# Feed-forward down-projection: chunk order rotated, with the last chunk's hidden combinations split ahead of time and staged through DRAM

A Trainium2 kernel in Tile, reviewed for correctness before it was run.

## The reference

~~~python
import jax, jax.numpy as jnp
from jax import lax
import numpy as np
D_MODEL = 1024
BATCH = 1
SEQ = 2048
DEPTH = 1
N_MEM = 256
HEAD_DIM = 64
N_GMLP_GROUPS = 6
N_FOX_HEADS = 6
N_MEM_HEADS = 4
D_GMLP = N_GMLP_GROUPS * HEAD_DIM
D_FOX = N_FOX_HEADS * HEAD_DIM
D_MEMQ = N_MEM_HEADS * HEAD_DIM
D_MIX = D_GMLP + D_FOX + D_MEMQ
D_IN = 2 * D_GMLP + 3 * D_FOX + N_FOX_HEADS + D_MEMQ
CHUNK = 128
Q_BLOCK = 128
D_FF = 4 * D_MODEL
RMS_EPS = 1e-6
NEG_INF = -1e30
kernel_name = "hybrid_gmlp_fox_memxattn_block"
def rmsnorm(x, g):
    xf = x.astype(jnp.float32)
    y = xf * lax.rsqrt(jnp.mean(jnp.square(xf), axis=-1, keepdims=True) + RMS_EPS)
    return (y * g.astype(jnp.float32)).astype(x.dtype)
def gmlp_spatial_gating(u, v, w_s, b_s, v_norm_g):
    B, S, _ = u.shape
    n_chunks = S // CHUNK
    u = jax.nn.gelu(u)
    v = jax.nn.gelu(v).reshape(B, S, N_GMLP_GROUPS, HEAD_DIM)
    v = rmsnorm(v, v_norm_g.reshape(N_GMLP_GROUPS, HEAD_DIM))
    v = v.reshape(B, n_chunks, CHUNK, N_GMLP_GROUPS, HEAD_DIM)
    w_causal = jnp.tril(w_s)
    mixed = jnp.einsum('gts,bcsgd->bctgd', w_causal, v)
    mixed = mixed + b_s.T[None, None, :, :, None].astype(mixed.dtype)
    return u * mixed.reshape(B, S, D_GMLP)
def forgetting_attention(q, k, v, log_f):
    B, S, H, dh = q.shape
    scale = dh ** -0.5
    c = jnp.cumsum(log_f, axis=1).transpose(0, 2, 1)
    q = q.transpose(0, 2, 1, 3)
    k = k.transpose(0, 2, 1, 3)
    v = v.transpose(0, 2, 1, 3)
    outs = []
    for i in range(S // Q_BLOCK):
        start, end = i * Q_BLOCK, (i + 1) * Q_BLOCK
        qb = q[:, :, start:end]
        kb = k[:, :, :end]
        vb = v[:, :, :end]
        s = jnp.einsum('bhtd,bhsd->bhts', qb, kb).astype(jnp.float32) * scale
        s = s + c[:, :, start:end, None] - c[:, :, None, :end]
        mask = jnp.arange(end)[None, :] <= jnp.arange(start, end)[:, None]
        s = jnp.where(mask, s, NEG_INF)
        p = jax.nn.softmax(s, axis=-1).astype(vb.dtype)
        outs.append(jnp.einsum('bhts,bhsd->bthd', p, vb))
    o = jnp.concatenate(outs, axis=1)
    return o.reshape(B, S, H * dh)
def memory_cross_attention(qm, mem_n, w_kv):
    B, S, _ = qm.shape
    M = mem_n.shape[1]
    km, vm = jnp.split(mem_n @ w_kv, 2, axis=-1)
    q = qm.reshape(B, S, N_MEM_HEADS, HEAD_DIM)
    km = km.reshape(B, M, N_MEM_HEADS, HEAD_DIM)
    vm = vm.reshape(B, M, N_MEM_HEADS, HEAD_DIM)
    s = jnp.einsum('bthd,bmhd->bhtm', q, km).astype(jnp.float32) * (HEAD_DIM ** -0.5)
    p = jax.nn.softmax(s, axis=-1).astype(vm.dtype)
    o = jnp.einsum('bhtm,bmhd->bthd', p, vm)
    return o.reshape(B, S, D_MEMQ)
def setup_inputs(seed: int = 0) -> dict:
    key = jax.random.key(seed)
    ks = jax.random.split(key, 17)
    f32 = jnp.float32
    def nrm(k, shape, scale):
        return jax.random.normal(k, shape, f32) * scale
    def gain(k, shape):
        return 1.0 + 0.05 * jax.random.normal(k, shape, f32)
    return {
        "x": jax.random.normal(ks[0], (BATCH, SEQ, D_MODEL), f32),
        "mem": jax.random.normal(ks[1], (BATCH, N_MEM, D_MODEL), f32),
        "norm_pre_mix": gain(ks[2], (DEPTH, D_MODEL)),
        "norm_post_mix": gain(ks[3], (DEPTH, D_MODEL)),
        "norm_pre_ffn": gain(ks[4], (DEPTH, D_MODEL)),
        "norm_post_ffn": gain(ks[5], (DEPTH, D_MODEL)),
        "norm_mem": gain(ks[6], (DEPTH, D_MODEL)),
        "w_in": nrm(ks[7], (DEPTH, D_MODEL, D_IN), D_MODEL ** -0.5),
        "b_forget": 3.0 + 0.5 * jax.random.normal(ks[8], (DEPTH, N_FOX_HEADS), f32),
        "gmlp_v_norm": gain(ks[9], (DEPTH, D_GMLP)),
        "gmlp_w_s": nrm(ks[10], (DEPTH, N_GMLP_GROUPS, CHUNK, CHUNK), CHUNK ** -0.5),
        "gmlp_b_s": 1.0 + 0.1 * jax.random.normal(ks[11], (DEPTH, N_GMLP_GROUPS, CHUNK), f32),
        "w_mem_kv": nrm(ks[12], (DEPTH, D_MODEL, 2 * D_MEMQ), D_MODEL ** -0.5),
        "w_out": nrm(ks[13], (DEPTH, D_MIX, D_MODEL), D_MIX ** -0.5),
        "w_ff1": nrm(ks[14], (DEPTH, D_MODEL, D_FF), D_MODEL ** -0.5),
        "w_ff2": nrm(ks[15], (DEPTH, D_FF, D_MODEL), D_FF ** -0.5),
    }
def reference(x, mem, norm_pre_mix, norm_post_mix, norm_pre_ffn, norm_post_ffn, norm_mem,
              w_in, b_forget, gmlp_v_norm, gmlp_w_s, gmlp_b_s, w_mem_kv, w_out, w_ff1, w_ff2):
    splits = np.cumsum([D_GMLP, D_GMLP, D_FOX, D_FOX, D_FOX, N_FOX_HEADS]).tolist()
    B, S, _ = x.shape
    for l in range(DEPTH):
        h = rmsnorm(x, norm_pre_mix[l])
        z = h @ w_in[l]
        g_u, g_v, f_q, f_k, f_v, f_gate, m_q = jnp.split(z, splits, axis=-1)
        out_a = gmlp_spatial_gating(g_u, g_v, gmlp_w_s[l], gmlp_b_s[l], gmlp_v_norm[l])
        log_f = jax.nn.log_sigmoid((f_gate + b_forget[l]).astype(jnp.float32))
        out_b = forgetting_attention(
            f_q.reshape(B, S, N_FOX_HEADS, HEAD_DIM),
            f_k.reshape(B, S, N_FOX_HEADS, HEAD_DIM),
            f_v.reshape(B, S, N_FOX_HEADS, HEAD_DIM),
            log_f)
        mem_n = rmsnorm(mem, norm_mem[l])
        out_c = memory_cross_attention(m_q, mem_n, w_mem_kv[l])
        y = jnp.concatenate([out_a, out_b, out_c], axis=-1) @ w_out[l]
        x = x + rmsnorm(y, norm_post_mix[l])
        h = rmsnorm(x, norm_pre_ffn[l])
        f = jnp.square(jax.nn.relu(h @ w_ff1[l])) @ w_ff2[l]
        x = x + rmsnorm(f, norm_post_ffn[l])
    return x
_drawn_inputs = setup_inputs
def setup_inputs(seed=0):
    import zlib
    import numpy as np
    out = dict(_drawn_inputs(seed))
    spreads = {}
    factors = {'norm_mem': 8.0, 'gmlp_v_norm': 18.278, 'b_forget': 32.616, 'gmlp_b_s': 6.304}
    for name, (base, spread) in spreads.items():
        noise = np.random.default_rng([zlib.crc32(name.encode()), seed]).standard_normal(out[name].shape)
        drawn = base * np.exp(spread * noise) if base else spread * noise
        out[name] = __import__('jax').numpy.asarray(drawn.astype(out[name].dtype))
    for name, factor in factors.items():
        out[name] = (out[name] * factor).astype(out[name].dtype)
    return out
~~~

## The kernel before

This version passed the check below.

Parts that the change does not touch are left out, as marked.

~~~python
import heapq
from contextlib import ExitStack
import concourse.bass as bass
import concourse.tile as tile
from concourse import mybir
from concourse._compat import with_exitstack
from concourse.masks import make_identity
F32 = mybir.dt.float32
F32R = mybir.dt.float32r
AF = mybir.ActivationFunctionType
ALU = mybir.AluOpType
AX = mybir.AxisListType
PSUM = bass.MemoryType.PSUM
P = 128
S = 2048
D = 1024
KT = D // P
NT = S // P
HD = 64
NH = 6
NG = 6
NMH = 4
NM = 256
DG = NG * HD
DF = NH * HD
DM = NMH * HD
DFF = 4 * D
EPS = 1e-6
BIG = 1e30
C_GU, C_GV, C_FQ, C_FK, C_FV = 0, DG, 2 * DG, 2 * DG + DF, 2 * DG + 2 * DF
C_MQ = 2 * DG + 3 * DF + NH
QB = 512
NQB = S // QB
SB = 1024
NSB = S // SB
def f32(ap):
    return ap.bitcast(F32)
class Op:
# ... lines 39 to 42 left out
class Plan:
    SEEN = {"PE": 0.21, "ACT": 0.18, "DVE": 0.18, "Pool": 0.18, "SP": 0.1}
    SAME = {"PE": 0.0, "ACT": 0.12, "DVE": 0.13, "Pool": 0.1, "SP": 0.0}
# ... lines 46 to 51 left out
    def run(self):
# ... lines 53 to 64 left out
        while True:
# ... lines 66 to 90 left out
            now = events[0][0]
            while events and events[0][0] <= now:
                _, kind, _, o = heapq.heappop(events)
                if kind == 0:
# ... lines 95 to 109 left out
def kernel_body(
    ctx: ExitStack,
    tc: tile.TileContext,
    x: bass.AP,
# ... lines 114 to 129 left out
):
# ... lines 131 to 133 left out
    def pool(name, bufs, space=bass.MemoryType.SB, side="left"):
        return tc.tile_pool(name=name, bufs=bufs, space=space, side=side, reuse_waits="tile")
    cp = ctx.enter_context(pool("const", 1))
    dp = ctx.enter_context(tc.tile_pool(name="scratch", bufs=1, space=bass.MemoryType.DRAM))
    ident = cp.tile([P, P], F32, name="ident")
    make_identity(nc, ident)
    eps_t = cp.tile([P, 1], F32, name="eps_t")
    nc.vector.memset(eps_t, EPS)
    def dram(name, shape, dt=F32):
        return dp.tile(shape, dt, name=name, tag=name)
    qhl = [[dram(f"q{w}_{p}", [P, S]) for p in range(3)] for w in ("hi", "lo")]
    khl = [[dram(f"k{w}_{p}", [P, S]) for p in range(3)] for w in ("hi", "lo")]
    mhl = [[dram(f"m{w}_{p}", [P, S]) for p in range(2)] for w in ("hi", "lo")]
    v_d = dram("v_d", [NT, P, NH, 2 * HD])
    c_d = dram("c_d", [NH, S], F32)
    r_d = dram("r_d", [NH + NMH, NQB, QB])
    ctx_d = [dram(f"ctx_{b}", [4, P, KT, P]) for b in range(NQB)]
    x1_d = dram("x1_d", [NT, P, D], F32)
    bq_d = [dram(f"bq{s}", [4, P, 4, KT // 2, P]) for s in range(NSB)]
    b_d = [{m: dram(f"b{s}_{m}", [P, 4, KT // 2, P]) for m in range(1, 8)} for s in range(NSB)]
    ws_d = {m: dram(f"ws_{m}", [KT // 2, P, 512]) for m in (7, 5, 6, 4)}
    vm_d = dram("vm_d", [P, 2, NMH, 2 * HD])
    km_d = [dram(f"km{w}", [2, P, NM]) for w in range(2)]
    hid_d = [
        [[dram(f"hid{s}_{c}_{n}", [P, 4, 512]) for n in range(2)] for c in range(DFF // (4 * P))] for s in range(NSB)
    ]
    def load(dst, src):
        nc.sync.dma_start(f32(dst), src)
    def store(dst, src):
        nc.gpsimd.dma_start(dst, f32(src))
    def split(hi, lo, src, scale=1.0, eng=None):
        a = nc.scalar.activation(hi, src, AF.Copy, scale=scale)
        if scale == 1.0:
            return a, (eng or nc.vector).tensor_tensor(out=lo, in0=src, in1=f32(hi), op=ALU.subtract)
        return a, nc.vector.scalar_tensor_tensor(
            out=lo, in0=src, scalar=scale, in1=f32(hi), op0=ALU.mult, op1=ALU.subtract
        )
    def mm3(acc, lh, ll, rh, rl, first, last, more=False):
        nc.tensor.matmul(acc, lh, rh, start=first, stop=False, skip_group_check=more)
        nc.tensor.matmul(acc, lh, rl, start=False, stop=False, skip_group_check=more)
        nc.tensor.matmul(acc, ll, rh, start=False, stop=last, skip_group_check=more)
    def rstd_of(pool, ss, n, name, bufs=None):
        r = pool.tile(list(ss.shape), F32, name=name, bufs=bufs)
# ... lines 177 to 179 left out
    def bcast_row(pool, ap, n, name, tag=None):
        t = pool.tile([P, n], F32, name=name, tag=tag or name, bufs=1)
        nc.sync.dma_start(t, ap.partition_broadcast(P))
        return t
    KH = KT // 2
    ORDER = (1, 7, 2, 6, 4, 5, 3)
    def combos(pl, src, nm, dst, q):
        (b11, b21), (b12, b22) = [(t[:, :KH, :], t[:, KH:, :]) for t in src]
        def tmp(m):
            return pl.tile([P, KH, P], F32, name=f"t{nm}_{m}", tag="t")
# ... lines 190 to 204 left out
    def combo_tiles(pools, name):
        return {
            m: [pl.tile([P, 4, KH, P], F32R, name=f"{name}{w}_{m}", tag=f"b{w}_{m}") for w in range(2)]
# ... lines 208 to 210 left out
    def block_tile(at, name, dt=F32R):
        return at[0].tile([P, 4, KH, P], dt, name=name, tag=at[1])
    def fill(nm, order, raws, lows, own, pieces):
        dst = {}
        for m in order:
# ... lines 216 to 218 left out
            dst[m] = [block_tile(own[m], f"{nm}0_{m}"), block_tile(lows[m], f"{nm}1_{m}")]
            for part, _, eng, after in pieces(m):
                with behind(*after):
                    split(part(dst[m][0]), part(dst[m][1]), part(raw), eng=eng)
        return dst
    loads, marks = {}, {}
    def behind(*ins):
        st = ExitStack()
        for i in ins:
            st.enter_context(tc.issue_after(i.ins))
        return st
    def column_weights(raws, sc, wp, nm, src, urgent, eng):
        n = 2 * P // len(src)
        for half, raw in enumerate(raws):
            for i, s in enumerate(src):
                s = s[half * KH * P : (half + 1) * KH * P, :]
                loads[nm] = nc.sync.dma_start(raw[:, :, i * n : (i + 1) * n], s.rearrange("(k p) c -> p k c", p=P))
        (a11, a21), (a12, a22) = [(raw[:, :, :P], raw[:, :, P:]) for raw in raws]
        sm = {m: sc.tile([P, KH, P], F32, name=f"s{nm}_{m}", tag="s") for m in (7, 5, 6, 3)}
        eng.tensor_tensor(out=sm[7], in0=a11, in1=a21, op=ALU.subtract)
        eng.tensor_tensor(out=sm[5], in0=a21, in1=a22, op=ALU.add)
        eng.tensor_tensor(out=sm[6], in0=sm[5], in1=a11, op=ALU.subtract)
        eng.tensor_tensor(out=sm[3], in0=a12, in1=sm[6], op=ALU.subtract)
        of = {1: a11, 7: sm[7], 2: a12, 6: sm[6], 4: a22, 5: sm[5], 3: sm[3]}
        w = {}
        def part(m):
            with tc.high_priority() if urgent else ExitStack():
                w[m] = [wp.tile([P, KH, P], F32R, name=f"w{p}_{nm}_{m}", tag=f"w1{p}") for p in range(2)]
                split(w[m][0], w[m][1], of[m])
        return w, part
    def columns(nm, weights, h, kp, cp, px, py, emit, before):
# ... lines 250 to 257 left out
        def kept(a, acc):
            t = kp.tile([P, 512], F32, name=f"k{a}_{nm}", tag="k")
            marks[nm, a] = nc.scalar.copy(t, acc)
            return t
        def added(eng, f, n, a, b):
            c = cp.tile([P, 512], F32, name=f"c{f}{n}_{nm}", tag="c")
            marks[nm, f, n] = eng.tensor_tensor(out=c, in0=a, in1=b, op=ALU.add)
            emit(f, n, c, c)
        fx, fy, fz = [p.tile([P, 512], F32, name=f"f{a}{nm}", tag=t) for a, (p, t) in zip("xyz", (px, py, px))]
# ... lines 267 to 292 left out
    gate = cp.tile([P, NH, NT], F32, name="gate")
    call = cp.tile([P, NH, NT], F32, name="c_all")
# ... lines 295 to 304 left out
    bf = cp.tile([P, NH], F32, name="bf")
    root = cp.tile([P, 1], F32, name="root")
    nc.scalar.activation(root, eps_t, AF.Sqrt)
    wv = []
    def row_weights(name):
        return [wp.tile([P, KT, n_v], F32R, name=f"{name}{w}", tag=f"wv{w}") for w in range(2)]
    def value_weights(xp):
        wvt = row_weights("wv")
        for k in range(KT):
            raw = xp.tile([P, n_v], F32, name=f"wvr{k}", tag="b")
# ... lines 315 to 318 left out
    def rows_stage(s, h):
        with ExitStack() as st:
# ... lines 321 to 325 left out
            gain = xa.tile([P, D], F32, name=f"gain_pre{s}")
            def norm(i, xt, junk, hn):
                ss = cp.tile([P, 1], F32, name=f"ss{i}", tag="ss", bufs=2)
                nc.scalar.activation(junk, xt.rearrange("p (m c) -> p m c", m=2), AF.Square, accum_out=ss)
                r = rstd_of(cp, ss, D, "r", 2)
                nc.vector.scalar_tensor_tensor(out=hn, in0=xt, scalar=r, in1=gain, op0=ALU.mult, op1=ALU.mult)
            def halves(m, hl, src):
                (nc.vector.tensor_copy if m in (5,) else nc.scalar.copy)(hl[0], src)
                (nc.gpsimd if m in (7, 6, 4, 5) else nc.vector).tensor_tensor(
                    out=hl[1], in0=src, in1=f32(hl[0]), op=ALU.subtract
                )
            def load_pair_of_tiles(q):
                tiles = (8 * s + q, 8 * s + q + 4)
                xt = [xp.tile([P, D], F32, name=f"xt{i}", tag="x") for i in tiles]
# ... lines 340 to 346 left out
                b = rp.tile([P, 4, KH, P], F32, name=f"hb{s}_{q}", tag="raw")
                own = [xc.tile([P, KH, P], F32R, name=f"b12{w}_{s}_{q}", tag=f"b12{w}") for w in range(2)]
                hl = {m: [t[:, q] for t in h[m]] for m in h}
                hl[0] = own
                for e, ms in enumerate(((1, 2), (0, 3))):
                    hn = (xd if e and s + q != 1 else xa).tile([P, D], F32, name=f"h{tiles[e]}", tag="h")
                    norm(tiles[e], xt[e], b[:, ms[0] : ms[1] + 1 : ms[1] - ms[0]].rearrange("p m k t -> p m (k t)"), hn)
                    for half, m in enumerate(ms):
                        pt = ps_c.tile([P, KH, P], F32, name=f"pt{s}_{q}_{m}", tag="c")
# ... lines 356 to 361 left out
                t1, t3, t2, t4 = [xb.tile([P, KH, P], F32, name=f"t{m}_{s}_{q}", tag="b") for m in (5, 7, 6, 4)]
# ... lines 363 to 371 left out
            def rows(tiles, hl):
                for i, ms in zip(tiles, ((1, 2), (0, 3))):
                    acc = ps_x.tile([P, 512], F32, name=f"va{i}", tag="x")
# ... lines 375 to 377 left out
                    vs = xv.tile([P, NH, 2, HD], F32R, name=f"vs{i}", tag="vs")
# ... lines 379 to 387 left out
    def forget_sums():
        g2 = gate.rearrange("p h i -> p (h i)")
        NGT = NH * NT
        room = rp.tile([P, 2 * D], F32, name="ls", tag="raw")
# ... lines 392 to 411 left out
        pc = ps_c.tile([P, 512], F32, name="pc", tag="c")
        nc.tensor.matmul(pc[:, :NGT], tri, e, start=True, stop=True)
        pq = ps_c.tile([P, 512], F32, name="pq", tag="c")
# ... lines 415 to 423 left out
        pct = ps_c.tile([P, 512], F32, name="pct", tag="c")
# ... lines 425 to 427 left out
    def out_sums(kk, sc):
        raw = rp.tile([P, 2, D], F32, name=f"wor{kk}", tag="raw")
# ... lines 430 to 433 left out
        sm = {m: sc.tile([P, 512], F32, name=f"wos{kk}_{m}", tag="s") for m in (7, 5, 6, 4)}
# ... lines 435 to 440 left out
    def memory_keys(w1p, cp_):
        mT = [t[:, :, :NM] for t in row_weights("mT")]
        mt = [xp.tile([P, D], F32, name=f"mt{i}", tag="x") for i in range(2)]
        for i in range(2):
            nc.sync.dma_start(mt[i], mem[i * P : (i + 1) * P, :])
        room = rp.tile([P, 2, D], F32, name="mh", tag="raw")
        gm, hm = room[:, 0], room[:, 1]
        nc.sync.dma_start(gm, norm_mem[0].partition_broadcast(P))
        for i in range(2):
            ss = cp.tile([P, 1], F32, name=f"mss{i}")
# ... lines 451 to 453 left out
            for c in range(2):
                pt = ps_c.tile([P, KH, P], F32, name=f"ptm{i}_{c}", tag="c")
# ... lines 456 to 459 left out
        for kv_ in range(2):
            acc = [ps_c.tile([P, 512], F32, name=f"mk{kv_}_{p}", tag="c") for p in range(2)]
            raw = rp.tile([P, KT, DM], F32, name=f"wmr{kv_}", tag="raw")
            nc.sync.dma_start(raw, w_mem_kv[:, kv_ * DM : (kv_ + 1) * DM].rearrange("(k p) c -> p k c", p=P))
            for k2 in range(KH):
                w = [w1p.tile([P, KH, P], F32R, name=f"wm{kv_}_{k2}_{w}", tag=f"w1{w}") for w in range(2)]
# ... lines 466 to 476 left out
            for p in range(2):
                if kv_ == 0:
                    hi, lo = [cp_.tile([P, 512], F32R, name=f"km{t}{p}", tag=t)[:, :NM] for t in ("oh", "ol")]
# ... lines 480 to 482 left out
                else:
                    vt = cp_.tile([P, 512], F32R, name=f"vm{p}", tag="oh").rearrange("p (h w d) -> p h w d", h=NMH, w=2)
# ... lines 485 to 487 left out
    def gating_weights(hl, rows):
        for k in rows:
            raw = xp.tile([P, D], F32, name=f"wur{k}", tag="x")[:, : 2 * DG]
            nc.sync.dma_start(raw, w_in[k * P : (k + 1) * P, : 2 * DG])
            split(*gating_row(hl, k), raw)
    def gating_row(hl, k):
        wg[k] = [t.rearrange("p k c -> p (k c)")[:, k % 4 * 2 * DG : (k % 4 + 1) * 2 * DG] for t in hl]
        return wg[k]
    def columns_stage(s, h):
        with ExitStack() as st:
# ... lines 498 to 504 left out
            for n, (ca, cb, *to) in enumerate(jobs):
                nm = f"c{s}_{n}"
                if n == 0:
                    raws = [xp.tile([P, D], F32, name=f"wr{i}{nm}", tag="x") for i in range(2)]
                    raws = [t.rearrange("p (k c) -> p k c", k=KH) for t in raws]
                else:
                    raw = rp.tile([P, KT, 2 * P], F32, name=f"wr{nm}", tag="raw")
# ... lines 512 to 516 left out
                def emit(f, tn, c, own, nm=nm, to=to):
                    scale, dst, p = to[3 * f : 3 * f + 3]
                    hi = cp_.tile([P, 512], F32R, name=f"oh{f}{tn}_{nm}", tag="oh")
                    lo = cp_.tile([P, 512], F32R, name=f"ol{f}{tn}_{nm}", tag="ol")
# ... lines 521 to 539 left out
    EARLY, LATE = ORDER[:4], ORDER[4:]
# ... lines 541 to 548 left out
    with ExitStack() as st:
# ... lines 550 to 558 left out
        cmask = ep.tile([P, P], F32, name="cmask", bufs=1)
# ... lines 560 to 563 left out
        mhalf = mp.tile([P, NG], F32, name="mhalf")
        nc.vector.memset(mhalf, -0.5)
        wub = [wu.tile([P, 4, 2 * DG], F32R, name=f"wub{w}") for w in range(2)]
        gating_weights(wub, range(4, 8 - 2))
        gvn = mp.tile([P, DG], F32, name="gvn")
        bsT = mp.tile([P, NG], F32, name="bsT")
        b6 = kv.tile([P, QB], F32, name="b6", tag="v")[:NG, :P]
        nc.sync.dma_start(b6, gmlp_b_s[0])
        gw = [mp.tile([P, NG, P], F32R, name=f"gw{w}") for w in range(2)]
        gws = gp.tile([P, NG, P], F32, name="gws", tag="gl")
# ... lines 574 to 583 left out
        def load_pair(name, tag, hi, lo, half, cols):
            r = slice(half * HD, (half + 1) * HD)
            n = cols.stop - cols.start
            t = kq.tile([P, n], F32R, name=name, tag=tag, bufs={"k": 4, "mk": 1}.get(tag, 2))
# ... lines 588 to 590 left out
        def context(u, kt, half, b, pv, recip, at):
            t = {}
            d = r_d[2 * (kt - 3) + half, b]
            def rload():
                t["r"] = ep.tile([HD, P, 4], F32, name=f"cr{u}", tag="cr", bufs=1)
                nc.sync.dma_start(t["r"].rearrange("c p a -> c (p a)"), d.partition_broadcast(HD))
            def copy():
                t["t"] = ep.tile([HD, 512], F32, name=f"ct{u}", tag="ct", bufs=2)
                nc.scalar.copy(t["t"], pv()[HD:P, :])
            def add():
                nc.vector.tensor_tensor(out=t["t"], in0=pv()[:HD, :], in1=t["t"], op=ALU.add)
            def scale():
# ... lines 603 to 614 left out
        def products(u, nk, first, source, values, vfree, pfree, deps, at):
            tiles = {}
            for j in range(nk):
# ... lines 618 to 620 left out
                def transpose(j=j, a0=a0):
                    pt = tiles["pt", j] = ps_p.tile([P, 512], F32, name=f"pt{u}_{j}", tag="pt")
                    for a in range(a0, 4):
                        nc.tensor.transpose(pt[:, a * P : (a + 1) * P], source(a, j), ident)
                def high(j=j, a0=a0):
                    hi = tiles["hi", j] = tp.tile([P, 512], F32R, name=f"ph{u}_{j}", tag="ph")
                    nc.scalar.copy(hi[:, a0 * P :], tiles["pt", j][:, a0 * P :])
                def low(j=j, a0=a0):
                    lo = tiles["lo", j] = tp.tile([P, 512], F32R, name=f"pl{u}_{j}", tag="pl")
# ... lines 630 to 636 left out
                def product(j=j, q0=q0):
                    if j == 0:
                        tiles["pv"] = ps_o.tile([P, 512], F32, name=f"pv{u}", tag="pv")
# ... lines 640 to 653 left out
        def forgetting(h, b, at, final, head):
# ... lines 655 to 659 left out
            def loads():
                t["q"] = [load_pair(f"q{w}_{u}", f"q{w}", qhl[w][p], qhl[w][p], half, blk) for w in range(2)]
                t["ri"] = ep.tile([P, 4], F32, name=f"ri{u}", tag="ri", bufs=4)
                t["rs"] = ep.tile([P, 4, b + 1], F32, name=f"rs{u}", tag="rs", bufs=4)
            ld = chain("ld", op("SP", 1.4, loads, [], at, takes=["q", "ri"], late=3.0 * (at > 0)))
            for c in range(b + 1):
                def block(c=c):
                    ks = slice(c * QB, (c + 1) * QB)
                    kk[c] = load_pair(f"k{h}_{c}", "k", khl[0][p], khl[1][p], half, ks)
                    cc[c] = kv.tile([P, QB], F32, name=f"cb{h}_{c}", tag="cb", bufs=4)
                    nc.sync.dma_start(cc[c], c_d[h, ks].partition_broadcast(P))
                    vv[c] = kv.tile([P, 4, 2 * HD], F32R, name=f"v{h}_{c}", tag="v")
# ... lines 672 to 675 left out
            for a in range(4):
                i = 4 * b + a
                qs = slice(a * P, (a + 1) * P)
                def masked(i=i, qs=qs):
                    t["cm", i] = ep.tile([P, P], F32, name=f"cm{h}_{i}", tag="cm", bufs=1)
                    nc.gpsimd.tensor_tensor(out=t["cm", i], in0=cc[b][:, qs], in1=cmask, op=ALU.add)
                cm = chain("cm", op("Pool", 0.417, masked, [ready[b]], at, takes=["cm"]))
                for c in range(b + 1):
# ... lines 684 to 686 left out
                    def scores(a=a, c=c, i=i, sn=sn, qs=qs):
                        sc = t["s", a, c] = ps_s.tile([P, 512], F32, name=f"s{h}_{i}_{c}", tag="s")
                        nc.tensor.matmul(sc[:, :sn], t["q"][0][:, qs], kk[c][:, :sn], start=True, stop=False)
                        nc.tensor.matmul(sc[:, :sn], t["q"][1][:, qs], kk[c][:, :sn], start=False, stop=True)
                    def maxima(a=a, c=c, i=i, cn=cn, full=full):
                        if c == 0:
                            t["mx", a] = ep.tile([P, NQB + 1], F32, name=f"mx{h}_{i}", tag="mx", bufs=4)
                        pr = t["p", a, c] = pp.tile([P, 512], F32, name=f"p{h}_{i}_{c}", tag="p")
# ... lines 695 to 713 left out
                def minus(a=a, i=i, n=b + 1 + (a > 0)):
                    t["nm", a] = ep.tile([P, 1], F32, name=f"nm{h}_{i}", tag="nm", bufs=8)
# ... lines 716 to 742 left out
        def memory(h, b, at, keys={}):
# ... lines 744 to 746 left out
            def loads():
                t["q"] = [load_pair(f"q{w}_{u}", f"q{w}", mhl[w][p], mhl[w][p], half, blk) for w in range(2)]
                if b == 0:
                    keys[h] = load_pair(f"mk{h}", "mk", km_d[0][p], km_d[1][p], half, slice(0, NM))
                    keys["v", h] = kq.tile([P, 2, 2 * HD], F32R, name=f"mv{h}", tag="mv", bufs=1)
                    load(keys["v", h], vm_d[:, :, h])
                t["ri"] = ep.tile([P, 4], F32, name=f"ri{u}", tag="ri", bufs=4)
                t["mx"] = ep.tile([P, 4], F32, name=f"mmx{u}", tag="mmx", bufs=4)
            ld = chain("ld", op("SP", 1.6, loads, [], at, takes=["q", "ri"] + ["mk", "mv"] * (b == 0), late=3.0))
            exps = []
            for a2 in range(2):
                def scores(a2=a2):
                    sc = t["s", a2] = ps_s.tile([P, 2, NM], F32, name=f"s{u}_{a2}", tag="s")
# ... lines 760 to 766 left out
                def exp(a2=a2):
                    pr = t["p", a2] = pp.tile([P, 512], F32, name=f"p{u}_{a2}", tag="p")
# ... lines 769 to 792 left out
        def out_weights(near, after, at):
            for n in range(len(EARLY) * KH):
                m, kk = EARLY[n // KH], n % KH
                t = {}
                def wload(n=n, m=m, kk=kk, t=t):
                    t["raw"] = pp.tile([P, 512], F32, name=f"wor{n}", tag="p")
# ... lines 799 to 812 left out
        def gating(at0, rate):
            at = at0
            t = {}
            def bias():
                t["pb"] = ps_g.tile([P, 512], F32, name="pb", tag="g")
# ... lines 818 to 830 left out
            for k in range(8 - 2, 8):
                hl = gating_row(wub, k)
                for w in range(2):
                    cs = slice(w * DG, (w + 1) * DG)
                    def wload(k=k, w=w, cs=cs):
                        t["wur", k, w] = pp.tile([P, 512], F32, name=f"wur{k}_{w}", tag="p")[:, :DG]
                        nc.sync.dma_start(t["wur", k, w], w_in[k * P : (k + 1) * P, cs])
                    def wsplit(k=k, w=w, cs=cs, hl=hl, low=False):
                        if low:
                            src, hi = t["wur", k, w], f32(hl[0][:, cs])
# ... lines 841 to 850 left out
            for g in range(NG):
                def turn(g=g):
                    t["gwt", g] = ps_g.tile([P, 512], F32, name=f"gwt{g}", tag="g")
# ... lines 854 to 863 left out
            for b in range(NT // 4):
                zc = [[], []]
                for j in range(4):
                    i = 4 * b + j
                    ht = []
                    def tokens(i=i):
                        s, e, q = i // 8, i // 4 % 2, i % 4
                        t["hr", i] = xp.tile([P, D], F32, name=f"hr{i}", tag="x").rearrange("p (k t) -> p k t", k=KT)
# ... lines 872 to 876 left out
                    for k2 in range(2):
                        ks = slice(k2 * KH, (k2 + 1) * KH)
                        def thigh(i=i, k2=k2, ks=ks):
                            for w in range(2):
                                t["ht", i, w, k2] = hp.tile(
# ... lines 882 to 890 left out
                    for w in range(2):
                        def project(k, i=i, w=w):
                            if k == 0:
                                t["ga", w] = ps_g.tile([P, 512], F32, name=f"ga{i}_{w}", tag="g")
# ... lines 895 to 899 left out
                        def zcopy(b=b, i=i, j=j, w=w):
                            if j == 0:
                                t["z", b, w] = gp.tile([P, 4, DG], F32, name=f"z{w}_{b}", tag=f"z{w}", bufs=(2, 2)[w])
# ... lines 903 to 926 left out
                for j in range(4):
                    def square(b=b, j=j):
                        if j == 0:
                            t["sq", b] = gp.tile([P, 4, DG], F32, name=f"gsq{b}", tag="gl")
                            t["ss", b] = gp.tile([P, 4 * NG], F32, name=f"gss{b}", tag="gss")
# ... lines 932 to 938 left out
                    def rstd(b=b, j=j):
                        if j == 0:
                            t["r", b] = gp.tile([P, 4 * NG], F32, name=f"gr{b}", tag="gr")
# ... lines 942 to 954 left out
                    def vhigh(b=b, j=j):
                        if j == 0:
                            t["gh", b] = gp.tile([P, 4, DG], F32R, name=f"gh{b}", tag="gh")
                        nc.scalar.copy(t["gh", b][:, j], t["z", b, 1][:, j])
                    def vlow(b=b, j=j):
                        if j == 0:
                            t["gl", b] = gp.tile([P, 4, DG], F32R, name=f"gl{b}", tag="gl")
# ... lines 962 to 981 left out
                for g in range(NG):
                    gs = slice(g * HD, (g + 1) * HD)
                    def mix(b=b, g=g, gs=gs):
                        acc = t["gm", g] = ps_g.tile([P, 4, HD], F32, name=f"gm{b}_{g}", tag="g")
# ... lines 986 to 994 left out
                for kt in range(3):
                    def turned(b=b, kt=kt):
                        pt = t["gpt", kt] = ps_g.tile([P, 512], F32, name=f"gpt{b}_{kt}", tag="g")
# ... lines 998 to 1001 left out
                    def gcopy(b=b, kt=kt):
                        t["gch", b, kt] = gp.tile([P, 4, P], F32, name=f"gch{b}_{kt}", tag="gch", bufs=1)
# ... lines 1004 to 1040 left out
    NPR = DFF // (2 * P)
    high, low = [{m: (late.get(m, big[0]), f"b{w}_{m}") for m in ORDER} for w in range(2)]
    def up_weights(s, pr):
        cs = slice(2 * pr * P, 2 * (pr + 1) * P)
        raw = rps[pr % 2].tile([P, KT, 2 * P], F32, name=f"wrf{s}_{pr}", tag="raw")
        return column_weights((raw[:, :KH], raw[:, KH:]), sc, w1p, f"f{s}_{pr}", (w_ff1[:, cs],), s + pr > 0, nc.gpsimd)
    with ExitStack() as st:
# ... lines 1048 to 1053 left out
        def late_weights():
# ... lines 1055 to 1060 left out
            )
            low.update(lows)
        def out_pair(j):
            s, q = divmod(j, 4)
            raw = rps[j % 2].tile([P, 2, KT, P], F32, name=f"cr{j}", tag="raw")
            for e in range(2):
                nc.sync.dma_start(raw[:, e], ctx_d[2 * s + e][q])
            a11, a12 = raw[:, 0, :KH], raw[:, 0, KH:]
            a21, a22 = raw[:, 1, :KH], raw[:, 1, KH:]
            sm = {m: sc.tile([P, KH, P], F32, name=f"cs{j}_{m}", tag="s") for m in (7, 5, 6, 3)}
            nc.gpsimd.tensor_tensor(out=sm[7], in0=a11, in1=a21, op=ALU.subtract)
            nc.gpsimd.tensor_tensor(out=sm[5], in0=a21, in1=a22, op=ALU.add)
            nc.gpsimd.tensor_tensor(out=sm[6], in0=sm[5], in1=a11, op=ALU.subtract)
            nc.gpsimd.tensor_tensor(out=sm[3], in0=a12, in1=sm[6], op=ALU.subtract)
            of = {1: a11, 7: sm[7], 2: a12, 6: sm[6], 4: a22, 5: sm[5], 3: sm[3]}
            tiles = (8 * s + q, 8 * s + q + 4)
            xt, y, s2 = [], [], []
            for i in tiles:
                xt.append(xp.tile([P, D], F32, name=f"xr{i}", tag="stg"))
                nc.sync.dma_start(xt[-1], x[i * P : (i + 1) * P, :])
                y.append(yps[j % 2].tile([P, D], F32, name=f"y{i}", tag="y"))
                s2.append(io.tile([P, 2], F32, name=f"ys{i}", tag="ys", bufs=4))
            fx, fy, fz = [ps_x.tile([P, 512], F32, name=f"o{a}{j}", tag="x") for a in "xyz"]
            halves = [slice(n * 512, (n + 1) * 512) for n in range(2)]
            def product(acc, m, first):
                c = [w1p.tile([P, KH, P], F32R, name=f"cx{w}_{j}_{m}", tag=f"w1{w}") for w in range(2)]
                marks["o", j, "c", m] = split(*c, of[m])
                hi, lo = [w.rearrange("p k a c -> p k (a c)") for w in wo[m]]
                for k in range(KH):
                    mm3(acc, c[0][:, k], c[1][:, k], hi[:, k], lo[:, k], first and k == 0, k == KH - 1, True)
            def kept(a, acc):
                t = kp.tile([P, 512], F32, name=f"ko{a}_{j}", tag="k")
                nc.scalar.copy(t, acc)
                return t
            def squares(e, n, src):
                sq = io.tile([P, 512], F32, name=f"sq{j}_{e}{n}", tag="sq", bufs=1)
                marks["o", j, "q", e, n] = nc.scalar.activation(
                    sq, src, AF.Square, accum_out=s2[e][:, n : n + 1]
                )
            def added(eng, e, n, a, b):
                c = y[e][:, halves[n]]
                marks["o", j, "y", e, n] = eng.tensor_tensor(out=c, in0=a, in1=b, op=ALU.add)
                squares(e, n, c)
            if j == 0:
# ... lines 1105 to 1121 left out
            for e in (1, 0):
                i = tiles[e]
                ss = s2[e][:, 0:1]
                marks["o", j, "s", e] = nc.vector.tensor_tensor(out=ss, in0=s2[e][:, 0:1], in1=s2[e][:, 1:2], op=ALU.add)
                r = rstd_of(io, ss, D, f"yr")
                for n, ns in enumerate(halves):
                    src = fx if (e, n) == (0, 1) else y[e][:, ns]
                    nc.vector.scalar_tensor_tensor(
                        out=y[e][:, ns], in0=src, scalar=r, in1=gpost[:, ns], op0=ALU.mult, op1=ALU.mult
                    )
                marks["o", j, "x", e] = nc.vector.tensor_tensor(out=xt[e], in0=xt[e], in1=y[e], op=ALU.add)
                store(x1_d[i], xt[e])
                ss = s2[e][:, 1:2]
                marks["o", j, "h", e] = nc.scalar.activation(y[e], xt[e], AF.Square, accum_out=ss)
                r = rstd_of(io, ss, D, f"hr")
                marks["o", j, "t", e] = nc.vector.scalar_tensor_tensor(out=y[e], in0=xt[e], scalar=r, in1=gpre, op0=ALU.mult, op1=ALU.mult)
                pt = ps_t.tile([P, KT, P], F32, name=f"pty{i}", tag="nt_ps")
# ... lines 1139 to 1144 left out
    with ExitStack() as st:
        cp_ = st.enter_context(pool("ccol3", 3))
        pend = None
        def up_blocks(s, raws):
            def pieces(m):
# ... lines 1150 to 1152 left out
                n = len(o) // 2
                after = [marks["o", 7, *x] for x in (o[:n], o[n:])] if o and not s else ()
                return [(lambda t, c=c: t[:, c], b_d[s][m][:, c], e, after) for c, e in zip(sl, engs)]
            return fill(f"h2_{s}", ORDER, raws, low, high, pieces)
        for s in range(NSB):
            for pr in range(NPR):
                w = up_weights(s, pr)
                if s + pr == 0:
                    raws = {m: low[m] for m in ORDER}
                    raws[1] = extra
                    low.update({m: raws[b] for b, m in zip(ORDER, ORDER[1:])})
                    h = up_blocks(0, raws)
                def emit(f, n, src, own, s=s, pr=pr):
                    c = src if own is not None else cp_.tile([P, 512], F32, name=f"c{f}{n}_f{s}_{pr}", tag="c")
                    marks["e", s, pr, f, n] = nc.scalar.activation(c, src, AF.Relu)
                    nc.scalar.activation(c, c, AF.Square)
                    ff = 2 * pr + f
                    nc.sync.dma_start(hid_d[s][ff // 4][n][:, ff % 4, :], c)
                py = (ps_t, "nt_ps") if s + pr else (ps_x, "x")
                pend = columns(f"f{s}_{pr}", w, h, kp, cp_, (ps_x, "x"), py, emit, pend)
            pend()
            pend = None
            if s + 1 < NSB:
                low = {m: (late.get(m, big[0]), f"b1_{m}") for m in ORDER}
                with tc.high_priority(), pool("h2raw", 2, side="right") as hr:
                    h = up_blocks(s + 1, {m: (hr, "r") for m in ORDER})
    ff_st.close()
    NCH = DFF // (4 * P)
    with ExitStack() as st:
        bp = st.enter_context(pool("w2c", 14))
        sc = st.enter_context(pool("gsum", 8))
        ap = st.enter_context(pool("hcmb", 11))
        yps = [st.enter_context(pool(f"yacc{n}", 1)) for n in range(4)]
        fin = st.enter_context(pool("fin", 1))
        rp = st.enter_context(pool("fraw", 2, side="right"))
        tq = st.enter_context(pool("t2", 1, side="right"))
        ld = st.enter_context(pool("hld", 3, side="right"))
        gf = fin.tile([P, D], F32, name="gain_ff")
        yac = [yps[i // 4].tile([P, D], F32, name=f"ya{i}") for i in range(NT)]
        ps_f = {b: st.enter_context(pool(f"ps_g{b}", n, PSUM)) for b, n in (('x', 4), ('y', 2), ('z', 2))}
        def chunk_weights(c):
            src = []
            for g in range(2):
                raw = rp.tile([P, 2, D], F32, name=f"w2r{c}_{g}", tag="raw")
                r0 = (4 * c + 2 * g) * P
                with tc.issue_after(loads["f1_10"].ins) if c == 0 else ExitStack():
                    nc.sync.dma_start(raw, w_ff2[r0 : r0 + 2 * P, :].rearrange("(k p) c -> p k c", p=P))
                b11, b12 = raw[:, 0, :512], raw[:, 0, 512:]
                b21, b22 = raw[:, 1, :512], raw[:, 1, 512:]
                t = {m: tq.tile([P, 512], F32, name=f"t{c}_{g}_{m}", tag=f"t{g}{m}") for m in (7, 6, 4)}
# ... lines 1203 to 1208 left out
            def part(m):
# ... lines 1210 to 1214 left out
                with tc.high_priority() if c > 0 else behind(*after):
                    w[m] = []
                    for g in range(2):
                        hl = [bp.tile([P, 512], F32R, name=f"w2{p}_{c}_{g}_{m}", tag=f"w2{p}") for p in range(2)]
                        split(hl[0], hl[1], src[g][m])
                        w[m].append(hl)
            return w, part
        def unit(c, s, n, q):
            nm = f"{c}_{s}_{n}_{q}"
            with tc.high_priority() if c + s + n > 0 else ExitStack():
                raw = ld.tile([P, 4, 2 * P], F32, name=f"hr{nm}", tag="hr")
                nc.sync.dma_start(raw, hid_d[s][c][n][:, :, 2 * q * P : 2 * (q + 1) * P])
                v = raw.rearrange("p (g f) t -> p g f t", f=2)
                a11, a12, a21, a22 = v[:, :, 0, :P], v[:, :, 1, :P], v[:, :, 0, P:], v[:, :, 1, P:]
                t = {m: sc.tile([P, 2, P], F32, name=f"hs{nm}_{m}", tag="s") for m in (7, 5, 6, 3)}
                nc.gpsimd.tensor_tensor(out=t[7], in0=a11, in1=a21, op=ALU.subtract)
                nc.gpsimd.tensor_tensor(out=t[5], in0=a21, in1=a22, op=ALU.add)
                nc.gpsimd.tensor_tensor(out=t[6], in0=t[5], in1=a11, op=ALU.subtract)
                nc.gpsimd.tensor_tensor(out=t[3], in0=a12, in1=t[6], op=ALU.subtract)
            src = {1: a11, 7: t[7], 2: a12, 6: t[6], 4: a22, 5: t[5], 3: t[3]}
# ... lines 1235 to 1238 left out
            def part(m):
                with tc.high_priority() if c + s + n > 0 else ExitStack():
                    h[m] = [ap.tile([P, 2, P], F32R, name=f"hc{p}_{nm}_{m}", tag=f"hc{p}") for p in range(2)]
                    split(h[m][0], h[m][1], src[m])
            def add(y, a, first):
                if c == 0 and first:
                    nc.scalar.copy(y, a)
                else:
                    nc.vector.tensor_tensor(out=y, in0=a, in1=y, op=ALU.add)
            def run(w, m):
                bank, first = {7: "y", 4: "y", 2: "z"}.get(m, "x"), m in (1, 7, 2)
                if first:
                    acc[bank] = ps_f[bank].tile([P, 512], F32, name=f"g{bank}{nm}", tag=bank)
                a = acc[bank]
                for g in range(2):
                    mm3(
                        a, h[m][0][:, g, :], h[m][1][:, g, :], w[m][g][0], w[m][g][1],
                        first and g == 0, g == 1, True,
                    )
                if m in (1, 2):
                    add(ye[:, lo], a, m == 1)
                elif m == 3:
                    add(ye[:, hi], a, True)
                elif m in (5, 7):
                    add(yo[:, hi], a, m == 7)
                else:
                    add(yo[:, lo], a, m == 6)
                if c == NCH - 1:
                    rows(m)
            s2, x1, final = {}, {}, (s, n) == (NSB - 1, 1)
            def rows(m):
                if m == 6:
                    t = None if final else rp.tile([P, 2, D], F32, name=f"x1_{e}", tag="raw")
                    for k in range(2):
                        x1[k] = ld.tile([P, D], F32, name=f"x1_{e}_{k}", tag="hr") if final else t[:, k, :]
# ... lines 1274 to 1279 left out
                if not last:
                    s2[gi] = fin.tile([P, 2], F32, name=f"fs2{gi}", tag="fs2", bufs=4)
                sq = fin.tile([P, 512], F32, name=f"sq{gi}_{m}", tag="sq")
                nc.scalar.activation(sq, y[:, hf], AF.Square, accum_out=s2[gi][:, int(last) : int(last) + 1])
                eng = nc.vector if final and q and last else nc.gpsimd
                eng.tensor_tensor(out=y[:, hf], in0=y[:, hf], in1=gf[:, hf], op=ALU.mult)
                if not last:
                    return
                ss = fin.tile([P, 1], F32, name=f"fss{gi}", tag="fss", bufs=4)
                nc.vector.tensor_tensor(out=ss, in0=s2[gi][:, 0:1], in1=s2[gi][:, 1:2], op=ALU.add)
                r = rstd_of(fin, ss, D, "fr", 4)
                for h in (lo, hi):
                    nc.vector.scalar_tensor_tensor(
                        out=y[:, h], in0=y[:, h], scalar=r, in1=x1[gi - e][:, h], op0=ALU.mult, op1=ALU.add
                    )
                    nc.sync.dma_start(out[gi * P : (gi + 1) * P, h], y[:, h])
            return part, run
        pend = None
        for c in range(NCH):
            w, wpart = chunk_weights(c)
            if c == 1:
                nc.sync.dma_start(gf, norm_post_ffn[0].partition_broadcast(P))
            for s in range(NSB):
                for n in range(2):
                    us = [unit(c, s, n, q) for q in range(2)]
                    if (c, s, n) == (NCH - 1, NSB - 1, 1):
                        order = [(k, m) for k in range(2) for m in (1, 7, 6, 2, 5, 4, 3)]
                    else:
                        order = [(k, m) for m in ORDER[:-1] for k in range(2)]
                    for k, m in order:
                        part, run = us[k]
                        wpart(m)
                        if c == NCH - 1 and m == 7:
                            for m2 in ORDER:
                                wpart(m2)
                        part(m)
                        run(w, m)
                        if m == 1 and pend:
                            pend.pop(0)()
                        if m == 5 and (0, 3) not in order:
                            part(3)
                            if k == 1:
# ... lines 1322 to 1325 left out
_INS = [
# ... lines 1327 to 1329 left out
_OUTS = [((1, S, D), "float32")]
def kernel(**inputs):
# ... lines 1332 to 1338 left out
    for name in _INS:
        a = _np.ascontiguousarray(inputs[name])
        arrays[f"in_{name}_dram"] = a
        args.append(nc.dram_tensor(f"in_{name}_dram", a.shape, _mybir.dt.from_np(a.dtype), kind="ExternalInput").ap())
    for i, (shape, dtype) in enumerate(_OUTS):
        dt = _mybir.dt.from_np(_np.dtype(dtype))
        args.append(nc.dram_tensor(f"out_{i}_dram", shape, dt, kind="ExternalOutput").ap())
# ... lines 1346 to 1351 left out
~~~

## The change

The last chunk of the second feed-forward matmul competes with the output rows for the scalar, vector and Pool engines. The change forms the Strassen combinations of hidden chunk 0, and their high/low float32r splits, while the second half of the up-projection is still running, and parks them in new DRAM tiles `hs_d`. The down-projection then walks the chunks as 1 to 7 followed by 0. Its final trip loads ready-made operand pairs instead of combining and splitting them.

~~~diff
--- before.py
+++ after.py
@@ -156,8 +156,9 @@
     km_d = [dram(f"km{w}", [2, P, NM]) for w in range(2)]
     hid_d = [
         [[dram(f"hid{s}_{c}_{n}", [P, 4, 512]) for n in range(2)] for c in range(DFF // (4 * P))] for s in range(NSB)
     ]
+    hs_d = [[[dram(f"hs{s}_{n}_{q}", [7, P, 2, 2 * P]) for q in range(2)] for n in range(2)] for s in range(NSB)]
     def load(dst, src):
         nc.sync.dma_start(f32(dst), src)
     def store(dst, src):
         nc.gpsimd.dma_start(dst, f32(src))
@@ -1141,10 +1142,29 @@
                 pts[e] = pt
             combos(tb, pts, f"y{j}", b_d[s], q)
         for j in range(NT // 2):
             out_pair(j)
+    def hidden_sums(raw, sm, eng):
+        v = raw.rearrange("p (g f) t -> p g f t", f=2)
+        a11, a12, a21, a22 = v[:, :, 0, :P], v[:, :, 1, :P], v[:, :, 0, P:], v[:, :, 1, P:]
+        eng.tensor_tensor(out=sm[7], in0=a11, in1=a21, op=ALU.subtract)
+        eng.tensor_tensor(out=sm[5], in0=a21, in1=a22, op=ALU.add)
+        eng.tensor_tensor(out=sm[6], in0=sm[5], in1=a11, op=ALU.subtract)
+        eng.tensor_tensor(out=sm[3], in0=a12, in1=sm[6], op=ALU.subtract)
+        return {1: a11, 7: sm[7], 2: a12, 6: sm[6], 4: a22, 5: sm[5], 3: sm[3]}
     with ExitStack() as st:
         cp_ = st.enter_context(pool("ccol3", 3))
+        lp, LATER = {}, (1, 3, 4, 6, 7, 9, 10, 12)
+        def last_chunk(s, n, q):
+            nm = f"{s}_{n}_{q}"
+            raw = lp["r"].tile([P, 4, 2 * P], F32, name=f"lr{nm}", tag="lr")
+            nc.sync.dma_start(raw, hid_d[s][0][n][:, :, 2 * q * P : 2 * (q + 1) * P])
+            sm = {m: lp["s"].tile([P, 2, P], F32, name=f"ls{nm}_{m}", tag="s") for m in (7, 5, 6, 3)}
+            of = hidden_sums(raw, sm, nc.gpsimd)
+            for k, m in enumerate(ORDER):
+                hl = lp["h"].tile([P, 2, 2, P], F32R, name=f"lh{nm}_{m}", tag="lh")
+                split(hl[:, 0], hl[:, 1], of[m])
+                nc.sync.dma_start(hs_d[s][n][q][k], f32(hl).rearrange("p w g t -> p w (g t)"))
         pend = None
         def up_blocks(s, raws):
             def pieces(m):
                 sl = [slice(2 * a, 2 * a + 2) for a in range(2)]
@@ -1169,14 +1189,18 @@
                     ff = 2 * pr + f
                     nc.sync.dma_start(hid_d[s][ff // 4][n][:, ff % 4, :], c)
                 py = (ps_t, "nt_ps") if s + pr else (ps_x, "x")
                 pend = columns(f"f{s}_{pr}", w, h, kp, cp_, (ps_x, "x"), py, emit, pend)
+                if s == NSB - 1 and pr in LATER:
+                    u = LATER.index(pr)
+                    last_chunk(u // 4, u // 2 % 2, u % 2)
             pend()
             pend = None
             if s + 1 < NSB:
                 low = {m: (late.get(m, big[0]), f"b1_{m}") for m in ORDER}
                 with tc.high_priority(), pool("h2raw", 2, side="right") as hr:
                     h = up_blocks(s + 1, {m: (hr, "r") for m in ORDER})
+                lp.update({a: st.enter_context(pool(f"l{a}", n, side="right")) for a, n in (("r", 1), ("s", 4), ("h", 7))})
     ff_st.close()
     NCH = DFF // (4 * P)
     with ExitStack() as st:
         bp = st.enter_context(pool("w2c", 14))
@@ -1189,13 +1213,15 @@
         ld = st.enter_context(pool("hld", 3, side="right"))
         gf = fin.tile([P, D], F32, name="gain_ff")
         yac = [yps[i // 4].tile([P, D], F32, name=f"ya{i}") for i in range(NT)]
         ps_f = {b: st.enter_context(pool(f"ps_g{b}", n, PSUM)) for b, n in (('x', 4), ('y', 2), ('z', 2))}
+        def chunk(c):
+            return (c + 1) % NCH
         def chunk_weights(c):
             src = []
             for g in range(2):
                 raw = rp.tile([P, 2, D], F32, name=f"w2r{c}_{g}", tag="raw")
-                r0 = (4 * c + 2 * g) * P
+                r0 = (4 * chunk(c) + 2 * g) * P
                 with tc.issue_after(loads["f1_10"].ins) if c == 0 else ExitStack():
                     nc.sync.dma_start(raw, w_ff2[r0 : r0 + 2 * P, :].rearrange("(k p) c -> p k c", p=P))
                 b11, b12 = raw[:, 0, :512], raw[:, 0, 512:]
                 b21, b22 = raw[:, 1, :512], raw[:, 1, 512:]
@@ -1220,27 +1246,26 @@
                         w[m].append(hl)
             return w, part
         def unit(c, s, n, q):
             nm = f"{c}_{s}_{n}_{q}"
-            with tc.high_priority() if c + s + n > 0 else ExitStack():
-                raw = ld.tile([P, 4, 2 * P], F32, name=f"hr{nm}", tag="hr")
-                nc.sync.dma_start(raw, hid_d[s][c][n][:, :, 2 * q * P : 2 * (q + 1) * P])
-                v = raw.rearrange("p (g f) t -> p g f t", f=2)
-                a11, a12, a21, a22 = v[:, :, 0, :P], v[:, :, 1, :P], v[:, :, 0, P:], v[:, :, 1, P:]
-                t = {m: sc.tile([P, 2, P], F32, name=f"hs{nm}_{m}", tag="s") for m in (7, 5, 6, 3)}
-                nc.gpsimd.tensor_tensor(out=t[7], in0=a11, in1=a21, op=ALU.subtract)
-                nc.gpsimd.tensor_tensor(out=t[5], in0=a21, in1=a22, op=ALU.add)
-                nc.gpsimd.tensor_tensor(out=t[6], in0=t[5], in1=a11, op=ALU.subtract)
-                nc.gpsimd.tensor_tensor(out=t[3], in0=a12, in1=t[6], op=ALU.subtract)
-            src = {1: a11, 7: t[7], 2: a12, 6: t[6], 4: a22, 5: t[5], 3: t[3]}
+            if c < NCH - 1:
+                with tc.high_priority() if c + s + n > 0 else ExitStack():
+                    raw = ld.tile([P, 4, 2 * P], F32, name=f"hr{nm}", tag="hr")
+                    nc.sync.dma_start(raw, hid_d[s][chunk(c)][n][:, :, 2 * q * P : 2 * (q + 1) * P])
+                    sm = {m: sc.tile([P, 2, P], F32, name=f"hs{nm}_{m}", tag="s") for m in (7, 5, 6, 3)}
+                    src = hidden_sums(raw, sm, nc.gpsimd)
             h, acc = {}, {}
             e = s * 8 + 4 * n + 2 * q
             ye, yo = yac[e], yac[e + 1]
             lo, hi = slice(0, 512), slice(512, D)
             def part(m):
                 with tc.high_priority() if c + s + n > 0 else ExitStack():
-                    h[m] = [ap.tile([P, 2, P], F32R, name=f"hc{p}_{nm}_{m}", tag=f"hc{p}") for p in range(2)]
-                    split(h[m][0], h[m][1], src[m])
+                    hl = ap.tile([P, 2, 2, P], F32R, name=f"hc{nm}_{m}", tag="hc")
+                    h[m] = [hl[:, 0], hl[:, 1]]
+                    if c < NCH - 1:
+                        split(hl[:, 0], hl[:, 1], src[m])
+                    else:
+                        load(hl.rearrange("p w g t -> p w (g t)"), hs_d[s][n][q][ORDER.index(m)])
             def add(y, a, first):
                 if c == 0 and first:
                     nc.scalar.copy(y, a)
                 else:
~~~

## The check

The check is the build for the chip, then a run in the instruction-level simulator with its race detector on. The run must end, and the outputs must be finite and agree with the reference within bounds. The ways it can end:

A. it passes
B. a data race: two accesses to the same memory (SBUF, PSUM or DRAM) that nothing orders, a PSUM bank conflict among them
C. a semaphore race: a wait that different increments can meet, or an increment or clear that is not ordered with a wait and can change what the wait sees
D. deadlock or hang: instructions wait on each other for ever, whether the build finds the cycle, the simulator stops, or the run times out
E. NaN or inf turns up in an output or on the way
F. wrong values: finite, but they differ from the reference by more than the check allows
G. a read of memory that was never written or still holds another tile's data, or an access out of bounds
H. the build refuses the kernel: no space, an operand or instruction that the hardware rules do not allow, or a check of the builder such as low-precision accumulation
I. the chip stops the program with an error

## The review, before the run

**SBUF space (least trusted).** The new right-side pools hold `lr` 1 × 4 KiB, `s` 4 × 1 KiB and `lh` 7 × 2 KiB, together 22 KiB per partition.
- They open after `h2raw` has closed. That pool held 2 × [P,4,KH,P], or 16 KiB, so the up stage's peak grows by at most 6 KiB.
- The part of `ff_st` that fixes the remaining room is not shown.
- The output stage ran on top of the same shared tiles. It appears to have held two `stg` tiles (8), two `y` pools (about 16), two gains (8), `sq` (2) and the combination temporaries. That exceeds the 6 KiB of `ccol3` plus 22.
- In the last stage, `hcmb` was 2 tags × 11 × 1 KiB and is now 1 tag × 11 × 2 KiB, so it is unchanged.

**hid_d, written then read early.** `last_chunk` reads `hid_d[s][0][n]`, which needs ff 0..3, so pr 0 and 1.
- For u = 0..3 the half is s = 0, which `pend()` completed before the second half began.
- For u = 4..7 the half is s = 1, at pr 7, 9, 10 and 12. Even if `columns` defers its tail by one trip, pr 1 is emitted by the end of trip 2.
- Both sides are DRAM tiles in the tracked pool, so the read waits for the store.

**hs_d coverage.** `LATER` has eight entries, all below NPR = 16. `u // 4, u // 2 % 2, u % 2` visits each (s, n, q) once.
- Each visit writes all seven slices [P,2,256], `k` following `ORDER`. The reader uses `ORDER.index(m)`, so slices match.
- No byte is read unwritten. Each tile is written once, so no later write can overtake a read.

**lp lifetime.** `lp` is filled at the end of trip s = 0 and used only when `s == NSB - 1`. The pools sit on `st` and close before `ff_st.close()`, in stack order.

**Slots and deadlock, up stage.** One call takes 1 `lr`, 4 `s` and 7 `lh`, exactly the pool sizes. For its slots, the next call waits on Pool combinations, splits and stores traced earlier.
- The first 16 KiB of the right side may later become `fraw`, so the first `w2r` loads may wait for the u = 7 tiles. That costs prefetch time.
- `issue_after(loads["f1_10"].ins)` points from the later stage to the earlier one. No up-stage instruction waits on a down-stage one, so there is no cycle.

**Slots, last chunk.** The old code allocated `hc0` and `hc1` together, eleven each; one `hc` tile with eleven slots behaves the same.
- First writes keep code order, so eager high-priority loads cannot take the slot of an earlier part.
- The `hr` tag now carries only raws of c ≤ 6 and the four final `x1` tiles. With three slots, the fourth waits for rows of k = 0, traced earlier.
- `raw` for `x1` is still preceded by the forced `wpart` pass.

**Chunk rotation.** `r0` and the `hid_d` index both use `chunk(c)`, so weights and hidden rows pair up: c = 0..6 give 1..7 and c = 7 gives 0, matching `hid_d[s][0]`.
- `c == 0 and first` and `c == NCH - 1` mean first and last trip, so they rightly keep the loop index.
- `src` is unset for c = 7, but `part` reads it only under `c < NCH - 1`.

**Shapes and dtypes.** `hl[:, 0]` is [P,2,128], matching `of[m]`. `h[m][0][:, g, :]` is [P,128] as before. Store and load both use the `p w (g t)` view bitcast to F32, as `load` already does for other F32R operands.

**PSUM and engines.** The new code touches no PSUM. Pool works on SBUF only. Accumulation flags and banks are unchanged.

**Numerics.** The hi/lo bits make an exact round trip. Only the order of chunk addition changes, at float32 rounding level.

Chances: A 80%, B 3%, C 1%, D 5%, E 1%, F 2%, G 2%, H 5%, I 1%.

Forecast: A.

## The result

The version passed the check. It also gave the right result on a Trainium2 chip.

## Which parts matter

Each of these was run through the same check:

- the change without its part at lines 1224 to 1242 (from `with tc.high_priority() if c + s + n > 0 else ExitStack():`) of the kernel before: gave wrong values ("output 0 (1, 2048, 1024): relative error 7.449e-01 (under 2e-2 is asked for); farthest at (0, 1003, 916): -1.3087379932403564 for 5.276414394378662")

## Why

**Pairing of weights and hidden rows.** This is the only place a run tests directly.
- `r0 = (4 * chunk(c) + 2 * g) * P` rotates the rows of `w_ff2`. `hid_d[s][chunk(c)][n]` rotates the hidden tiles in step. With NCH = 8, trips 0 to 6 take chunks 1 to 7.
- Trip 7 takes chunk 0 of the weights and reads `hs_d`, which was built from `hid_d[s][0][n]`.
- The run without the edit to `unit` loads `hid_d[s][c]` again, while the weights stay rotated. Every trip then multiplies hidden chunk c by weight chunk (c + 1) % 8. It gave "relative error 7.449e-01".
- No race, refused read or hang was reported, since each access in that variant is legal and ordered. Only the comparison caught it.

**Trip number and chunk number kept apart.** `if c == 0 and first` makes the first trip copy into `yac`, and `c == NCH - 1` starts the output rows on the last trip. Both must stay with the trip. Had the copy tested `chunk(c) == 0`, trip 0 would have added to unwritten `yac`. Trip 7 would have overwritten the sum of seven chunks (not run).

**Coverage and slice order of `hs_d`.** `LATER` has eight entries, all below NPR = 4096 / 256 = 16. Its index u gives every (s, n, q) once. The writer stores slice `k` of `enumerate(ORDER)` and the reader takes `ORDER.index(m)`, so the seven slices match. Indexing the reader by `m` would have fetched the wrong combination for m = 1, 3 and 6 and run past slice 6 at m = 7 (not run).

**Early reads of `hid_d`.** Chunk 0 needs up-projection pairs 0 and 1.
- For u = 0 to 3 the half is s = 0, which `pend()` closed before the second half.
- For u = 4 to 7 the half is s = 1, reached at pr 7, 9, 10 and 12. The work of pr 1 that is handed on as `pend` goes to the `columns` call of pr 2.
- Writers are therefore traced before readers. Tile orders the accesses through the DRAM tiles, as it did for the older `hid_d` round trip. Placing an s = 1 entry at pr 1 could have traced a read ahead of its write (not run, and the body of `columns` is partly left out).

**Slots.** One `last_chunk` call needs 1 `lr`, 4 `s` and 7 `lh` tiles, exactly the sizes of the new pools. `sm[6]` and `sm[3]` read `sm[5]` and `sm[6]`, and the four fit together. For its slots, a later call waits on the Pool combinations, splits and stores of an earlier one, all traced before it. In the last stage, two tags of 11 × 1 KiB became one tag of 11 × 2 KiB.

**Operands through DRAM.** The store writes `f32(hl)` and `load` fills the F32R tile through `f32(dst)`, both in the `p w (g t)` order. The bits return unchanged. The kernel before already loaded F32R value tiles through such a view, as in `load(keys["v", h], vm_d[:, :, h])`.

**What is not settled.** SBUF room in the up stage rests on the passing build, because the pools of `ff_st` are left out above. The left-out run writes `hs_d` but does not read it, so it does not test that path; for that, only the runs of the whole version speak. Whether the change saves time is not shown.

## On a chip

The version also gave the right result on a Trainium2 chip, so correctness there does not rest on the simulator alone. The Trainium skill's page "DMA: Bandwidth & Descriptors" says that two DMAs on one queue are not ordered without a wait on the first one's completion semaphore, so the DRAM round trip through `hs_d` depends on the waits Tile emits. Nothing shown gives the time on the chip.

## The review in hindsight

The forecast was right. The step that decided it was the chunk rotation: "`r0` and the `hid_d` index both use `chunk(c)`, so weights and hidden rows pair up", followed by the check that `c == 0 and first` and `c == NCH - 1` stay with the loop index. The run with `unit` left as before confirms that this pairing carries the result.

The count of `hs_d` slices, the match of `k` with `ORDER.index(m)`, and the slot count of 1, 4 and 7 were each closed by a line of code.

SBUF space was named as the least trusted place. That argument compared with an output stage that "appears to have held" certain tiles, so it was an estimate and not a sum over all live pools. The pools that fix the room are left out above, and the review said so. No real flaw stands out.

## What to carry to other kernels

When a loop over accumulated chunks is rotated, list every use of the loop index and decide for each whether it means the trip or the chunk. Both factors of each product must move together, while the first-write and last-trip tests stay with the trip. In the run above, rotating only one factor built, ran to the end and gave finite wrong values, so only the comparison found it. When work is staged early through DRAM, check that every slice is written once, in the order the reader indexes it, and wait on completion instead of trusting queue order.
